# A change to a kernel

A Trainium2 kernel in Tile. Each change is traced through the code before it is run; then its result is given, and at the end why.

## The inputs

From the reference program:

~~~python
D_MODEL = 1024
BATCH = 1
SEQ = 256
DEPTH = 1
D_MIX = D_MODEL
RWKV_WIDTH = D_MIX // 2
RWKV_HEAD_DIM = 64
RWKV_HEADS = RWKV_WIDTH // RWKV_HEAD_DIM
DECAY_LORA = 64
ICLR_LORA = 64
GATE_LORA = 128
GLA_V_WIDTH = D_MIX - RWKV_WIDTH
GLA_HEADS = 4
GLA_DV = GLA_V_WIDTH // GLA_HEADS
GLA_DK = GLA_DV // 2
GLA_K_WIDTH = GLA_HEADS * GLA_DK
GLA_GATE_LORA = 16
GLA_TAU = 16.0
GLA_CHUNK = 16
N_GROUPS = 4
EXPERTS_PER_GROUP = 8
N_EXPERTS = N_GROUPS * EXPERTS_PER_GROUP
TOP_K = 2
D_EXPERT = 512
MOE_BLOCK = 128
RMS_EPS = 1e-6
RWKV_GN_EPS = 64e-5
RWKV_SPLITS = (RWKV_WIDTH, RWKV_WIDTH, RWKV_WIDTH, DECAY_LORA, DECAY_LORA, ICLR_LORA, ICLR_LORA, GATE_LORA)
GLA_SPLITS = (GLA_K_WIDTH, GLA_K_WIDTH, GLA_V_WIDTH, GLA_GATE_LORA, GLA_GATE_LORA, GLA_V_WIDTH)
RWKV_COLS = sum(RWKV_SPLITS)
D_IN_PROJ = RWKV_COLS + sum(GLA_SPLITS)
DEPTH_2 = 2
N_EVEN = (DEPTH_2 + 1) // 2
N_ODD = DEPTH_2 // 2
Q_BLOCK = 128
EPS = 1e-6
SB_HEADS = 8
SB_HEAD_DIM = 64
MLA_HEADS = 8
def setup_inputs(seed=0):
    out = dict(first_inputs(seed))
    for name, value in second_inputs(seed + 1).items():
        if name != "x":
            out[name + "_2"] = value
    return out
def setup_inputs(seed=0):
    import zlib
    import numpy as np
    out = dict(_drawn_inputs(seed))
    spreads = {}
    factors = {'rw_ln_b': 4.122,
     'moe_b_coarse': 3.5,
     'moe_b_fine': 3.016,
     'att_q_latent_norm_2': 5.425,
     'att_kv_latent_norm_2': 3.754,
     'att_q_norm_2': 3.385,
     'att_k_norm_2': 4.162,
     'ssm_norm_2': 42.958,
     'ssm_a_re_2': 200.0,
     'dffn_norm_2': 5.68,
     'moe_norm_2': 4.348,
     'ssm_a_im_2': 2.9,
     'ssm_log_dt_2': 2.913,
     'ssm_b_re_2': 2.863,
     'ssm_b_im_2': 3.255,
     'ssm_c_re_2': 2.995,
     'ssm_c_im_2': 2.827}
    for name, (base, spread) in spreads.items():
        noise = np.random.default_rng([zlib.crc32(name.encode()), seed]).standard_normal(out[name].shape)
        drawn = base * np.exp(spread * noise) if base else spread * noise
        out[name] = jnp.asarray(drawn.astype(out[name].dtype))
    for name, factor in factors.items():
        out[name] = (out[name] * factor).astype(out[name].dtype)
    return out
~~~

## The kernel

This version passes the check below. Parts that the changes do not touch are left out, as marked.

~~~python
import math
from contextlib import ExitStack
import concourse.bass as bass
import concourse.tile as tile
from concourse import _compat
from concourse import mybir
from concourse.masks import make_identity
def _quiet(msg, *args, **kwargs):
    pass
_compat.warn_once_per_call_stack = _quiet
try:
    _compat.log.warn_once_per_call_stack = _quiet
# ... lines 13 to 19 left out
OP = mybir.AluOpType
AX = mybir.AxisListType
PSUM = bass.MemoryType.PSUM
T = 256
D = 1024
RMS_EPS = 1e-6
def bc(ap, axis, n):
    a = ap.unsqueeze(axis)
    s = list(a.shape)
    s[axis] = n
    return a.to_broadcast(s)
class Kern:
# ... lines 32 to 42 left out
    def ps(self):
        return self.pp.tile([128, 512], F32, name=self.name("ps"), tag="ps")
# ... lines 45 to 59 left out
    def ahead(self, engine=None):
# ... lines 61 to 78 left out
                    hi, lo = e["parts"] = tuple(self.split_pool.tile([128, 4, 512], F32R, name=self.name(n), tag=n, bufs=self.n_split) for n in ("wh", "wl"))
# ... lines 80 to 87 left out
    def split(self, hi, lo, src, engine=None):
# ... lines 89 to 115 left out
    def by_feature(self, hT, cols, ps=None, ahead=True):
        ps = ps or [self.ps() for _ in range((len(cols) + 1) // 2)]
# ... lines 118 to 127 left out
    def by_token(self, hT, n=512):
        ps = [self.ps(), self.ps()]
# ... lines 130 to 143 left out
        self.i2 = c.tile([128, 64], F32, name="i2")
# ... lines 145 to 178 left out
        nc.gpsimd.affine_select(out=v, in_=v, pattern=[[-b, nb], [0, b]], compare_op=OP.is_ge, fill=0.0, base=0, channel_multiplier=1)
        nc.gpsimd.affine_select(out=v, in_=v, pattern=[[b, nb], [0, b]], compare_op=OP.is_ge, fill=0.0, base=b - 1, channel_multiplier=-1)
    def tri(self, out, in_, kind):
        sgn = 1 if kind[0] == "l" else -1
        self.nc.gpsimd.affine_select(out=out, in_=in_, pattern=[[sgn, in_.shape[1]]], compare_op=OP.is_gt if kind[1] == "t" else OP.is_ge,
                                     fill=0.0, base=0, channel_multiplier=-sgn)
# ... lines 185 to 190 left out
        junk = pool.tile([128, D], F32, name=self.name("junk"), tag=tag or "junk", bufs=2 if tag else 1)
# ... lines 192 to 195 left out
    def norm_T(self, pool, wvec, tag=None, between=None):
        nc = self.nc
        both = pool.tile([128, 2, 8, T], F32R, name=self.name("hT"), tag="hT", bufs=1)
        hT = [both[:, i] for i in range(2)]
        with ExitStack() as es:
            tmp = pool if tag else es.enter_context(self.tc.tile_pool(name=self.name("norm"), bufs=1, reuse_waits="tile"))
            xn = tmp.tile([128, 2, D], F32, name=self.name("xn"), tag=tag or "xn", bufs=1)
            for b in range(2):
                r = self.rstd(tmp, self.x[:, b, :], D)
                nc.vector.tensor_scalar(xn[:, b, :], self.x[:, b, :], r, None, OP.mult)
            if between:
                between()
            self.transpose_in(xn, wvec, hT)
        return hT
    def transpose_in(self, xn, wvec, parts=None, whole=None):
# ... lines 211 to 255 left out
CH = 64
NCH = 4
# ... lines 258 to 265 left out
def pe(t):
    return "pe", t, 0.15
def dve(n, k=1):
    return "dve", k * (66 + n) / 960, 0.13
def act(n, k=1):
    return "act", k * (130 + n) / 1200, 0.15
def pool(n, k=1):
    return "pool", k * (0.12 + n * 0.0022), 0.1
# ... lines 274 to 312 left out
class Mixer:
    def __init__(self, K, moe):
        self.K, self.moe = K, moe
    def masks(self, pool, tmp_pool):
        K, nc = self.K, self.K.nc
# ... lines 318 to 336 left out
        tmp = mk("mtmp", [128, 128], tmp_pool)
# ... lines 338 to 366 left out
        for c0 in (1920, 2432, 2976, 512, 0, 1024):
# ... lines 368 to 372 left out
    def run(self, more):
        K, tc = self.K, self.K.tc
        with tc.tile_pool(name="mix", bufs=1) as self.mid, tc.tile_pool(name="mix2", bufs=1) as self.late:
            with tc.tile_pool(name="front", bufs=1) as self.front:
                for nm in ("sig0", "sig1", "av0", "av1"):
                    self.cm(self.late, nm)
                K.slots(self.late, 1, 0, 4, "krk")
                K.constants(self.front)
                K.begin(0, self.front, 2)
                self.start()
                schedule(self.gla(), self.inputs())
            with tc.tile_pool(name="rec", bufs=1, reuse_waits="tile") as self.sb:
                more()
                K.begin(1)
                self.rwkv()
# ... lines 388 to 390 left out
        K, nc, a, mid, front = self.K, self.K.nc, self.K.a, self.mid, self.front
        V = K.vec
# ... lines 393 to 396 left out
        self.hT = K.norm_T(front, V["ln1_w"], "tok", between)
        K.go(1)
        self.w2, self.gz = front.tile([128, 2, 512], F32, name="w2"), front.tile([128, 2, 512], F32, name="gz")
        for i, nm in enumerate(("rw_w2", "rw_a2")):
# ... lines 401 to 426 left out
        ps = yield from self.K.by_feature(self.hT, cols)
# ... lines 428 to 430 left out
        ps = yield from self.K.by_token(self.hT)
# ... lines 432 to 434 left out
        K, nc, front = self.K, self.K.nc, self.front
# ... lines 436 to 449 left out
        K, nc, a, mid, front, V = self.K, self.K.nc, self.K.a, self.mid, self.front, self.K.vec
# ... lines 451 to 474 left out
        both = front.tile([128, 2, 2, 512], F32, name="tok", tag="tok")
# ... lines 476 to 504 left out
        for hp in range(2):
# ... lines 506 to 530 left out
        for hp in range(2):
# ... lines 532 to 539 left out
        K, nc, gp, V = self.K, self.K.nc, self.front, self.K.vec
        def need(x):
            return until(lambda: x in self.ready)
        def tile(name, shape=(128, 2, NCH, CH), pool=gp, tag=None, bufs=1):
            return pool.tile(list(shape), F32, name=K.name(name), tag=tag or name, bufs=bufs)
        def fl(t):
            return t.rearrange("p n c t -> p (n c t)")
# ... lines 547 to 569 left out
        qi, kb, qh, at = (tile(n, blk, self.late, t) for n, t in (("gqi", "sig0"), ("gkb", "sig1"), ("gqh", "av0"), ("gat", "av1")))
# ... lines 571 to 655 left out
    def tt(self, name, shape, bufs=1, tag=None):
        return self.sb.tile(shape, F32, name=self.K.name(name), tag=tag or name, bufs=bufs)
# ... lines 658 to 661 left out
        nc, sb = self.K.nc, self.sb
# ... lines 663 to 675 left out
        self.s0 = [sb.tile([128, 4, 2, CH], F32, name=f"s0{d}") for d in range(2)]
# ... lines 677 to 733 left out
        K, nc = self.K, self.K.nc
# ... lines 735 to 745 left out
        K, nc, V = self.K, self.K.nc, self.K.vec
# ... lines 747 to 761 left out
        for hp in range(2):
# ... lines 763 to 771 left out
        K, nc, V, mid = self.K, self.K.nc, self.K.vec, self.late
        c = (i, NCH - 1 - i)[d]
        def tile(name):
            return mid.tile([128, 4, CH], F32, name=K.name(name), tag=f"{name}{d}", bufs=1)
        def fl(t):
            t = t.rearrange("p n t -> p (n t)")
            return t[:, ::-1] if d else t
        cum, pex, pin, pinv, bb, kd = (tile(n) for n in ("cum", "pex", "pin", "pinv", "bb", "kd"))
# ... lines 780 to 815 left out
        K, nc = self.K, self.K.nc
# ... lines 817 to 821 left out
        def fl(t):
            return t.rearrange("p b t -> p (b t)")
# ... lines 824 to 879 left out
        K, nc = self.K, self.K.nc
# ... lines 881 to 890 left out
        def mm(lhs, rhs, out, add=None):
# ... lines 892 to 914 left out
        K, nc = self.K, self.K.nc
        i, c, ar, w1, w2, tt_ = s["i"], s["c"], s["ar"], s["w1"], s["w2"], s["tt"]
        s0 = self.s0[d]
# ... lines 918 to 970 left out
        K, nc, V = self.K, self.K.nc, self.K.vec
# ... lines 972 to 980 left out
        nc.tensor.matmul(p, K.bd64, y, start=True, stop=True)
# ... lines 982 to 987 left out
        nc.tensor.matmul(p, K.bd64, sq, start=True, stop=True)
# ... lines 989 to 1000 left out
        K, nc = self.K, self.K.nc
# ... lines 1002 to 1014 left out
        K, nc = self.K, self.K.nc
# ... lines 1016 to 1036 left out
        K, moe = self.K, self.moe
        yield from until(lambda: ("x", 0) in self.over and ("x", 1) in self.over and min(self.done["advanced"]) == NCH)
        xT = [self.mid.tile([128, D], F32, name=K.name("xT"), tag=("gate", "glaT")[b], bufs=1).rearrange("p (k t) -> p k t", k=8) if b else None for b in range(2)]
        junk = self.mid.tile([128, 2, D], F32, name="junk", tag="vbd", bufs=1)
# ... lines 1041 to 1053 left out
        for _ in range(6):
            next(last)
        for _ in lockstep(first, last):
# ... lines 1057 to 1068 left out
    nc.gpsimd.iota(t, pattern=[[-1, 8]], base=8, channel_multiplier=0, allow_small_or_imprecise_dtypes=True)
    nc.gpsimd.tensor_scalar(t, t, 1.0 / 16, None, OP.mult)
class Moe1:
# ... lines 1072 to 1075 left out
        def load(nm, e, rows, r0, n, c0=0, cols=512):
# ... lines 1077 to 1090 left out
    def __init__(self, K, sb=None):
        self.K, self.sb = K, sb
    def load_router(self):
        K, nc, a = self.K, self.K.nc, self.K.a
        P = 128
# ... lines 1096 to 1101 left out
        for nm, o, n in (("moe_b_coarse", 0, 4), ("moe_b_fine", 4, 32)):
# ... lines 1103 to 1106 left out
        self.m, self.ohg, self.f8, self.best, self.two = (
            K.const.tile([P, 2, n], F32, name=f"rt_{nm}") for nm, n in (("m", 1), ("g", 4), ("f8", 8), ("best", 8), ("two", 8)))
    def square(self, b, junk):
        K, r = self.K, self.rs[:, b:b + 1]
        K.nc.scalar.activation(junk, K.x[:, b, :], AF.Square, accum_out=r)
    def rstd(self, b):
        K, r = self.K, self.rs[:, b:b + 1]
        K.nc.scalar.activation(r, r, AF.Identity, bias=K.eps, scale=1.0 / D)
        K.nc.gpsimd.tensor_tensor(r, r, K.m_half, OP.pow)
    def turn(self, b, h, xT):
        K, nc = self.K, self.K.nc
# ... lines 1118 to 1136 left out
        co, fi, m, ohg = lg[:, 0:4], lg[:, 4:36].rearrange("p (g e) -> p g e", g=4), self.m[:, b], self.ohg[:, b]
        cand, top, own = tmp[:, 0:4], tmp[:, 4:5], tmp[:, 8:40].rearrange("p (g e) -> p g e", g=4)
        nc.vector.tensor_reduce(m, co, axis=AX.X, op=OP.max)
# ... lines 1140 to 1153 left out
    def t(self, name, shape, bufs=1, dt=F32, tag=None):
        tag = tag or name
        pool = self.sb2 if tag == "ghid" else self.sb
        return pool.tile(shape, dt, name=self.K.name(name), tag=tag, bufs=bufs)
    def route(self):
        K, nc, a, sb = self.K, self.K.nc, self.K.a, self.sb
        P = 128
        self.slot = self.t("slot", [P, self.CAP])
        nc.gpsimd.iota(self.slot, pattern=[[1, self.CAP]], base=1, channel_multiplier=0, allow_small_or_imprecise_dtypes=True)
        ones = self.t("ones", [P, P])
        nc.gpsimd.memset(ones, 1.0)
        before = self.t("before", [P, P])
# ... lines 1166 to 1182 left out
        def weights():
            co, f8, m, m1, e1 = lg[:, :, 0:4], self.f8, self.m, self.best[:, :, 0:1], self.two
# ... lines 1185 to 1211 left out
    def general(self):
        K, nc, tc, a = self.K, self.K.nc, self.K.tc, self.K.a
        idx, cnt = self.t("idx", [128, 32]), self.t("cnt", [128, 1])
        nc.gpsimd.iota(idx, pattern=[[1, 32]], base=0, channel_multiplier=0, allow_small_or_imprecise_dtypes=True)
# ... lines 1216 to 1223 left out
        with tc.If(self.n_over > 0):
            for b in range(2):
                hT = self.t("g_hT", [128, 8, 128], tag="xg")
# ... lines 1227 to 1241 left out
        K, pend = self.K, None
# ... lines 1243 to 1260 left out
        K, nc = self.K, self.K.nc
        P = 128
# ... lines 1263 to 1278 left out
        K, nc = self.K, self.K.nc
        P, g, oh = 128, s["g"], s["oh"]
# ... lines 1281 to 1290 left out
    def expert_group(self, s, beside, last):
# ... lines 1292 to 1325 left out
        hT = self.t("hidT", [P, 4, P], tag="ghid")
# ... lines 1327 to 1375 left out
class Phase:
    def __init__(self, K, sb):
        self.K, self.sb = K, sb
    def t(self, name, shape, bufs=1, dt=F32, tag=None):
        return self.sb.tile(shape, dt, name=self.K.name(name), tag=tag or name, bufs=bufs)
def out_loads(K, src, n_k):
    return [(K.w_load(src, k0, c0, 512), True) for c0 in (0, 512) for k0 in range(0, n_k, 4)]
def out_add(K, lhs, n_k):
    nc = K.nc
    for h in range(2):
        p = [K.ps() for _ in range(2)]
# ... lines 1387 to 1397 left out
def rope_table():
# ... lines 1399 to 1401 left out
    return np.concatenate([np.cos(ang), np.sin(ang)], axis=1).astype(np.float32)
class Attention(Phase):
    COLS = ((0, 512), (512, 512), (1024, 512), (1536, 416))
    @classmethod
# ... lines 1406 to 1419 stand in the diff
        for dst, src in ((lnf, row_bcast(a, "ln_f_w", D)), (self.rope, a["rope"].rearrange("(b p) f -> p b f", p=P)),
                         (self.wq, a["att_w_q_up_2"][0].rearrange("(c p) f -> p c f", p=P)), (self.wkv, a["att_w_kv_up_2"][0]),
                         (self.gq, row_bcast(a, "att_q_norm_2", 96)), (self.gk, row_bcast(a, "att_k_norm_2", 96))):
            nc.sync.dma_start(dst, src)
            yield
        ones = self.ones = t("ones", [P, P])
        nc.gpsimd.memset(ones, 1.0)
        self.after = t("after", [P, P])
        K.tri(self.after, ones, "ge")
        self.neg_s, self.neg_c = t("neg_s", [P, P]), t("neg_c", [P, 2, P])
        for m, kind in ((self.neg_s, "lt"), (self.neg_c[:, 1], "ge")):
            K.tri(m, ones, kind)
            nc.vector.tensor_scalar(m, m, 1.0, 1e30, OP.subtract, OP.mult)
        nc.gpsimd.memset(self.neg_c[:, 0], 0.0)
    def front(self, i):
        K, nc = self.K, self.K.nc
        h = slice(i * 512, (i + 1) * 512)
        for w in range(2):
            for b in range(2):
                if w:
                    nc.vector.tensor_tensor(K.x[:, b, h], K.x[:, b, h], self.lnf[:, h], OP.mult)
                nc.scalar.activation(K.ps(), K.x[:, b, h], AF.Square, accum_out=self.ss[:, w, b, i:i + 1])
    def run(self):
        K, nc, V = self.K, self.K.nc, self.K.vec
        P = 128
        ss, r = self.ss, self.r
        nc.vector.tensor_tensor(r, ss[:, :, :, 0], ss[:, :, :, 1], OP.add)
        r1, r2, q = r[:, 0], r[:, 1], self.q
        nc.vector.tensor_scalar(r1, r1, 1.0 / D, RMS_EPS, OP.mult, OP.add)
        nc.vector.reciprocal(q, r1)
        nc.vector.tensor_tensor(r2, r2, q, OP.mult)
        nc.vector.tensor_scalar(r2, r2, 1.0 / D, RMS_EPS, OP.mult, OP.add)
        nc.gpsimd.tensor_tensor(r, r, K.m_half.unsqueeze(2).to_broadcast([P, 2, 2]), OP.pow)
        nc.vector.tensor_tensor(r2, r2, r1, OP.mult)
        xn = self.t("xn", [P, 2, D], tag="kT")
        for b in range(2):
            nc.vector.tensor_scalar(xn[:, b], K.x[:, b], r2[:, b:b + 1], None, OP.mult)
        K.go()
        self.hT = [self.t(f"hT{i}", [P, 8, T], dt=F32R) for i in range(2)]
        K.transpose_in(xn, V["att_norm_2"], self.hT)
        for b in range(2):
            nc.gpsimd.tensor_scalar(K.x[:, b], K.x[:, b], r1[:, b:b + 1], None, OP.mult)
        self.kz, self.qT, self.kT = self.t("kz", [P, 4, 2, T]), self.t("qT", [P, 8, T]), self.t("kT", [P, 8, T])
        nc.gpsimd.memset(self.kz, 0.0)
        nc.gpsimd.memset(self.qT[96:128], 0.0)
        nc.gpsimd.memset(self.kT[96:128], 0.0)
        self.ready = set()
        sticks, softs = iter(range(4)), iter(range(4))
        schedule(self.latents(), self.expand(0), self.expand(1), *(self.softs(softs) for _ in range(2)), *(self.sticks(sticks) for _ in range(3)),
                 self.inputs(), self.output())
    def need(self, *xs):
        return until(lambda: all(x in self.ready for x in xs))
    def inputs(self):
        K, nc, V = self.K, self.K.nc, self.K.vec
# ... lines 1474 to 1481 left out
        for i in range(2):
            ps = yield from K.by_feature(self.hT, [0, 128, 256, 384])
            for hp in range(2):
                pv = ps[hp].rearrange("p (n t) -> p n t", n=2)
# ... lines 1486 to 1500 left out
    def latents(self):
        K, nc, V = self.K, self.K.nc, self.K.vec
# ... lines 1503 to 1506 left out
        parts = ((0, 256), (256, 128))
        yield act(384, 2)
        junk = self.t("qj", [P, 8, 96], 2, tag="lb").rearrange("p h d -> p (h d)")
# ... lines 1510 to 1530 left out
    def expand(self, b):
# ... lines 1532 to 1534 left out
        gq, gk, wq, wkv, rope, lat, latT, vm = self.gq, self.gk, self.wq, self.wkv, self.rope, self.lat, self.latT, self.vm
        def rope_apply(dst, src, b, n):
            cos, sin = (bc(rope[:, b, i * 16:i * 16 + 16], 1, n) for i in range(2))
            t1, t2 = (self.t(nm, [P, 8, 16], 2) for nm in ("rt1", "rt2"))
# ... lines 1539 to 1545 left out
        qn, junk = self.t("qn", [P, 8, 96], 2, tag="la"), self.t("qj", [P, 8, 96], 2, tag="lb")
# ... lines 1547 to 1572 left out
        for i in range(2):
# ... lines 1574 to 1576 left out
            pv = p.rearrange("p (h d) -> p h d", h=4)
# ... lines 1578 to 1580 left out
        junk = self.t("qj", [P, 8, 96], 2, tag="lb")
# ... lines 1582 to 1623 left out
    def stick(self, pr):
# ... lines 1625 to 1627 left out
        z, sp = self.t("sz", [P, 2, 384], 3), self.t("ssp", [P, 2, 384], 3)
# ... lines 1629 to 1667 left out
    def softmax(self, pr):
# ... lines 1669 to 1706 left out
        for h in range(2):
            q, hd = slice(h * 64, h * 64 + 64), 2 * pr + h
# ... lines 1709 to 1712 left out
def ffn_loads(K, experts):
    out = []
    steps = [(w, f) for w in experts for f in range(7)]
    for s in range(len(steps) + 1):
        if s < len(steps):
            (wg, wu, _), f = steps[s]
            out += [(w, k0, f * 512, 512) for w in (wg, wu) for k0 in (0, 4)]
        if s:
            (_, _, wd), f = steps[s - 1]
            out += [(wd, 4 * f, c0, 512) for c0 in (0, 512)]
    return [(K.w_load(*z), True) for z in out]
class DenseFfn(Phase):
    NF = 7
# ... lines 1726 to 1732 stand in the diff
        y = [K.ps() for _ in range(4)]
        def down(f, hid):
            for i in range(2):
                wd = K.take()[0]
                for b in range(2):
                    for j in range(4):
                        K.mm3(y[2 * b + i], [z[:, j, b * 128:(b + 1) * 128] for z in hid], [z[:, j, :] for z in wd], f == 0 and j == 0, f == self.NF - 1 and j == 3)
                if f == self.NF - 1:
                    for b in range(2):
                        o = K.x[:, b, i * 512:(i + 1) * 512]
                        nc.vector.tensor_tensor(o, o, y[2 * b + i], OP.add)
                K.done(ahead=(f < self.NF - 1 or i == 0))
        before = None
        for f in range(self.NF):
            hid = [self.t(f"hid{i}", [128, 4, T], 2, F32R) for i in range(2)]
            cols = [0, 128, 256, 384]
            pg, pu = drive(K.by_feature(hT, cols)), drive(K.by_feature(hT, cols))
            for hp in range(2):
                s = self.t("silu", [128, 512], 2)
                nc.scalar.activation(s, pg[hp], AF.Silu)
# ... lines 1753 to 1764 stand in the diff
            [(K.w_load(K.a["ssm_w_glu_2"][0], 0, c0, 512), True) for c0 in (1024, 0, 1536, 512)]
    def prepare(self, open_keep):
        K, nc, a = self.K, self.K.nc, self.K.a
        P, N = 128, self.NT
        keep = self.keep = open_keep()
        with K.tc.tile_pool(name="s5prep", bufs=1, reuse_waits="tile", side="right") as tp:
            def t(nm, shape, tag=None):
                return tp.tile(shape, F32, name=K.name("p_" + nm), tag=tag or nm, bufs=1)
            st = t("st", [N, 3, P])
            for i, nm in enumerate(("ssm_a_re_2", "ssm_a_im_2")):
                nc.sync.dma_start(st[:, i, :], bass.AP(tensor=a[nm].tensor, offset=a[nm].offset, ap=[[P, N], [1, P]]))
            ld = t("ld", [N, 2])
            nc.sync.dma_start(ld, bass.AP(tensor=a["ssm_log_dt_2"].tensor, offset=a["ssm_log_dt_2"].offset, ap=[[2, N], [1, 2]]))
            bre, bim = t("bre", [P, N, 16]), t("bim", [P, N, 16])
            for o, nm in ((bre, "ssm_b_re_2"), (bim, "ssm_b_im_2")):
                nc.sync.dma_start(o, bass.AP(tensor=a[nm].tensor, offset=a[nm].offset, ap=[[16, P], [16 * P, N], [1, 16]]))
# ... lines 1781 to 1783 left out
            for _ in range(18):
# ... lines 1785 to 1787 left out
            for i in range(3):
                nc.tensor.transpose(p[:, i * N:(i + 1) * N], st[:, i, :], K.ident[0:N, 0:N])
            prm = t("prm", [P, 3, N])
            nc.vector.tensor_copy(prm.rearrange("p i n -> p (i n)"), p[:, 0:3 * N])
            are, aim, dt = prm[:, 0], prm[:, 1], prm[:, 2]
            def tt(o, x, y, op):
                nc.vector.tensor_tensor(o, x, y, op)
            def cmul(o, x, y, tmp):
                tt(o[0], x[0], y[0], OP.mult)
                yield
                tt(tmp, x[1], y[1], OP.mult)
                yield
                tt(o[0], o[0], tmp, OP.subtract)
                yield
                tt(o[1], x[0], y[1], OP.mult)
                yield
                tt(tmp, x[1], y[0], OP.mult)
                yield
                tt(o[1], o[1], tmp, OP.add)
                yield
# ... lines 1808 to 1811 left out
            mag, th = t("mag", [P, N]), t("th", [P, N])
# ... lines 1813 to 1817 left out
            tt(th, aim, dt, OP.mult)
            def reduce(x, tmp):
                nc.vector.tensor_scalar(tmp, x, 1.0 / (2 * math.pi), 12582912.0, OP.mult, OP.add)
                nc.vector.tensor_scalar(tmp, tmp, -12582912.0, None, OP.add)
                for c in (6.28125, 2 * math.pi - 6.28125):
                    nc.vector.scalar_tensor_tensor(x, tmp, -c, x, OP.mult, OP.add)
                nc.vector.tensor_scalar(x, x, 3.1415925, -3.1415925, OP.min, OP.max)
            def cos_sin(co, si, x, tmp):
                nc.scalar.activation(si, x, AF.Sin)
                yield
                nc.scalar.activation(tmp, x, AF.Sin, scale=0.5)
                yield
                tt(tmp, tmp, tmp, OP.mult)
                yield
                nc.vector.tensor_scalar(co, tmp, -2.0, 1.0, OP.mult, OP.add)
                yield
# ... lines 1834 to 1845 stand in the diff
            tt(ph, bc(th[:, :], 2, CH), bc(j[:, :], 1, N), OP.mult)
            yield
# ... lines 1848 to 1861 stand in the diff
            yield
            tt(den, are, are, OP.mult)
            yield
            tt(tmp, aim, aim, OP.mult)
            yield
            tt(den, den, tmp, OP.add)
            yield
            nc.vector.reciprocal(den, den)
            yield
            nc.vector.tensor_scalar(aim, aim, -1.0, None, OP.mult)
# ... lines 1872 to 1886 stand in the diff
                for i in range(4):
                    nc.tensor.transpose(p[:, i * P:(i + 1) * P], cx[:, i].rearrange("p h n -> p (h n)"), K.ident)
                pv = p.rearrange("p (i h c) -> p i h c", h=2, c=16)
                for h in range(2):
# ... lines 1891 to 2027 stand in the diff
        K.split(self.yT[0][:, q, :], self.yT[1][:, q, :], o)
        self.ready.add(q)
    def glu(self):
        K, nc = self.K, self.K.nc
        P = 128
        for i in range(2):
            ps = [[K.ps() for _ in range(2)] for _ in range(2)]
# ... lines 2035 to 2047 left out
            else:
                for p in ps:
                    w = K.take()[0]
                    for k in range(4):
                        yield pe(1.3)
# ... lines 2053 to 2059 stand in the diff
                nc.vector.scalar_tensor_tensor(s, s, 1.0, ps[1][b], OP.add, OP.mult)
                o = K.x[:, b, i * 512:(i + 1) * 512]
                nc.vector.scalar_tensor_tensor(o, s, 0.5, o, OP.mult, OP.add)
class Moe2(Phase):
# ... lines 2064 to 2071 left out
    def loads(cls, K):
# ... lines 2073 to 2077 left out
        def load(nm, e, k0, c0, n):
            def fn(t):
                w = expert(nm, e)[:, k0 * 128:(k0 + 4 // n) * 128, c0 * 512:(c0 + n) * 512].rearrange("e (c p) f -> p (e c) f", p=128)
# ... lines 2081 to 2083 left out
        def rows(e, c0, n, h):
            def fn(t):
                w = expert("down", e)[:, c0 * 512:(c0 + n) * 512].rearrange("e (p q) c -> p (e q) c", q=4 * n)
# ... lines 2087 to 2090 left out
        for s in range(len(steps) + 1):
            if s < len(steps):
                e, c0, n = steps[s]
# ... lines 2094 to 2103 left out
    def route(self):
        K, nc, a, sb = self.K, self.K.nc, self.K.a, self.sb
# ... lines 2106 to 2202 left out
    def general(self):
# ... lines 2204 to 2210 left out
        with tc.If(self.n_over > 0):
            for b in range(2):
                xw, hT = self.t("g_xn", [128, D], 2, tag="xg"), self.t("g_hT", [128, 8, 128], 2, tag="hid")
# ... lines 2214 to 2266 left out
    def gather(self, e):
# ... lines 2268 to 2276 left out
        xs = [self.t("xs", [P, 512], 2) for _ in range(2)]
# ... lines 2278 to 2399 left out
def body(ctx, tc, a, out, dbg=None):
    K = Kern(ctx, tc, a)
    nc = K.nc
    def show(nm):
        if dbg is not None and nm in dbg:
            nc.scalar.dma_start(dbg[nm].rearrange("(b p) d -> p b d", p=128), K.x)
    def pool(name, side=None):
        return tc.tile_pool(name=name, bufs=1, reuse_waits="tile", side=side)
    K.plan([Mixer.loads(K), Mixer.out_loads(K) + Moe1.loads(K), Attention.loads(K), DenseFfn.loads(K) + S5.loads(K) + Moe2.loads(K)])
    for b in range(2):
        nc.sync.dma_start(K.x[:, b], a["x"][0, b * 128:(b + 1) * 128])
    moe, extra, keep = Moe1(K), ExitStack(), ExitStack()
    def more():
        moe.load_router()
        K.slots(extra.enter_context(pool("extra1", "right")), 4, 1, 6)
    Mixer(K, moe).run(more)
    show("x1")
    with pool("moe1") as moe.sb, pool("ring1") as rp, pool("moe1b") as moe.sb2, pool("ring1b") as rp2:
        K.slots(extra.enter_context(pool("extra2", "right")), 2, 1, 2)
        K.slots(rp2, 4, 1)
        K.slots(rp, 9, 1)
# ... lines 2421 to 2431 stand in the diff
            K.begin(2, rp, 2)
            att.sb = sp
            att.run()
            show("x3")
        with ExitStack() as rest:
            rp = rest.enter_context(pool("ring3"))
            K.slots(rp, 3, 3)
# ... lines 2439 to 2450 stand in the diff
            K.slots(sp, 5, 3)
            K.parts_as_slots(3)
            moe.sb = sp
# ... lines 2454 to 2456 left out
def kernel(**inputs):
# ... lines 2458 to 2462 left out
    for name, v in list(inputs.items()) + [("rope", rope_table())]:
# ... lines 2464 to 2466 left out
    out = nc.dram_tensor("out_0_dram", (1, T, D), F32, kind="ExternalOutput").ap()
    with tile.TileContext(nc) as tc, ExitStack() as ctx:
        ctx.enter_context(tc.manual_schedule())
# ... lines 2470 to 2472 left out
~~~

## The check

Each version is built for the chip and then run in the instruction-level simulator with its race detector on. The run must end, and the outputs must be finite and agree with the reference within bounds. A version can fail by a data race, a semaphore race, a deadlock, NaN or inf, wrong values, a read of memory that it has not written, or a refusal by the build. The simulator fills memory that was never written with NaN and refuses most reads of bytes that still belong to an earlier tile. Tile gives a tile its slot at its first write; tiles of one tag take their slots in the order in which the code first writes them, while other ready work may be reordered; a deadlock over slots is found when the kernel is built.

## Change 1, to the kernel above

~~~diff
--- before.py
+++ after.py
@@ -1406,14 +1406,14 @@
     def loads(cls, K):
         w = K.a["att_w_in_2"][0]
         return [(K.w_load(w, k0, c0, n), True) for c0, n in (cls.COLS[3],) + cls.COLS[:3] for k0 in (0, 4)] + out_loads(K, K.a["att_w_out_2"][0], 8)
-    def prepare(self, open_pool):
+    def prepare(self, open_pool, open_front):
         K, nc, a = self.K, self.K.nc, self.K.a
         P = 128
-        keep = open_pool()
+        keep, early = open_pool(), open_front()
         def t(name, shape):
             return keep.tile(shape, F32, name="att_" + name)
         self.ss, self.r, self.q = t("nss", [P, 2, 2, 2]), t("nr", [P, 2, 2]), t("nq", [P, 2])
-        lnf, self.rope = t("lnf", [P, D]), t("rope", [P, 2, 32])
+        lnf, self.rope = early.tile([P, D], F32, name="att_lnf"), t("rope", [P, 2, 32])
         self.wq, self.wkv = t("wq", [P, 2, 768]), t("wkv", [P, 1024])
         self.gq, self.gk = t("gq", [P, 96]), t("gk", [P, 96])
         self.lnf = lnf
@@ -1726,7 +1726,7 @@
     @classmethod
     def loads(cls, K):
         return ffn_loads(K, [tuple(K.a[f"dffn_w_{n}_2"][0] for n in ("gate", "up", "down"))])
-    def run(self):
+    def run(self, beside):
         K, nc = self.K, self.K.nc
         hT = K.norm_T(self.sb, K.vec["dffn_norm_2"], "xn")
         K.go()
@@ -1753,12 +1753,16 @@
                 nc.vector.tensor_tensor(s, s, pu[hp], OP.mult)
                 hi, lo = (z[:, 2 * hp:2 * hp + 2].rearrange("p n t -> p (n t)") for z in hid)
                 K.split(hi, lo, s)
+            for _ in range(3):
+                next(beside, None)
             if before is not None:
                 down(*before)
             before = (f, hid)
+        for _ in beside:
+            pass
         down(*before)
 class S5(Phase):
-    NT = 16
+    NT, L = 16, 4
     @staticmethod
     def loads(K):
         return [(K.w_load(K.a["ssm_w_in_2"][0], k0, 0, 512), True) for k0 in (0, 4)] + \
@@ -1834,12 +1838,14 @@
             tmp = t("tmp", [P, N])
             yield
             reduce(th, tmp)
-            lam = t("lam", [P, 2, N])
+            lam = self.lam = keep.tile([P, 2, N], F32, name="s5lam")
             yield
             yield from cos_sin(lam[:, 0], lam[:, 1], th, tmp)
             tt(lam, lam, bc(mag[:, :], 1, 2), OP.mult)
             j = t("j", [P, CH])
-            nc.gpsimd.iota(j, pattern=[[2, CH]], base=2, channel_multiplier=0, allow_small_or_imprecise_dtypes=True)
+            nc.gpsimd.iota(j, pattern=[[1, CH]], base=1, channel_multiplier=0, allow_small_or_imprecise_dtypes=True)
+            nc.vector.tensor_scalar(th, th, float(self.L), None, OP.mult)
+            reduce(th, tmp)
             ph, t2 = t("ph", [P, N, CH]), t("t2", [P, N, CH])
             self.cos, self.sin = keep.tile([P, N, CH], F32, name="s5cos"), keep.tile([P, N, CH], F32, name="s5sin")
             yield
@@ -1848,14 +1854,10 @@
             reduce(ph, t2)
             yield
             yield from cos_sin(self.cos, self.sin, ph, t2)
-            self.rho, self.turn = keep.tile([P, N], F32, name="s5rho"), keep.tile([P, 2, 2, N], F32, name="s5turn")
+            self.rho = keep.tile([P, N], F32, name="s5rho")
             tt(self.rho, mag, mag, OP.mult)
             yield
-            tt(self.turn[:, 0], bc(self.rho, 1, 2), bc(self.cos[:, :, CH - 1], 1, 2), OP.mult)
-            yield
-            tt(self.turn[:, 1, 1], self.rho, self.sin[:, :, CH - 1], OP.mult)
-            yield
-            nc.vector.tensor_scalar(self.turn[:, 1, 0], self.turn[:, 1, 1], -1.0, None, OP.mult)
+            tt(self.rho, self.rho, self.rho, OP.mult)
             one, den, co = t("one", [P, N]), t("den", [P, N]), t("co", [P, 2, N])
             yield
             nc.vector.tensor_scalar(one, lam[:, 0], -1.0, None, OP.add)
@@ -1872,15 +1874,13 @@
             yield
             yield from cmul((co[:, 0], co[:, 1]), (one, lam[:, 1]), (are, aim), tmp)
             tt(co, co, bc(den[:, :], 1, 2), OP.mult)
-            bb, t3 = t("bb", [P, 2, 2, N, 16], "ph"), t("t3", [P, N, 16], "t2")
+            L = self.L
             def wide(x):
                 return [bc(x[:, r], 2, 16) for r in range(2)]
             yield
-            yield from cmul((bb[:, 1, 0], bb[:, 1, 1]), (bre, bim), wide(co), t3)
-            yield from cmul((bb[:, 0, 0], bb[:, 0, 1]), (bb[:, 1, 0], bb[:, 1, 1]), wide(lam), t3)
-            cc = self.cc = keep.tile([P, 4, N, 16], F32, name="s5cc")
+            cc = self.cc = keep.tile([P, 2, N, 16], F32, name="s5cc")
             for r, cn in enumerate(cns):
-                cx = t("cx", [P, 4, 2, 64])
+                cx = t("cx", [P, 4, 2, 64], "t2")
                 nc.gpsimd.tensor_copy(cx, bc(cn[:, :, :], 2, 2))
                 yield
                 p = K.ps()
@@ -1891,137 +1891,143 @@
                     q = slice(h * 64, h * 64 + 64)
                     nc.scalar.activation(cc[q, r], pv[q, :, h, :], AF.Copy, scale=(1.0, -1.0)[r])
                 yield
-            lre, lim = wide(lam)
-            tt(cc[:, 2], cc[:, 0], lre, OP.mult)
-            yield
-            tt(t3, cc[:, 1], lim, OP.mult)
-            yield
-            tt(cc[:, 2], cc[:, 2], t3, OP.add)
-            yield
-            tt(cc[:, 3], cc[:, 1], lre, OP.mult)
-            yield
-            tt(t3, cc[:, 0], lim, OP.mult)
-            yield
-            tt(cc[:, 3], cc[:, 3], t3, OP.subtract)
+            t3 = t("t3", [P, N, 16], "t2")
             gm = t("gm", [P, 2])
             nc.gpsimd.memset(gm, 0.0)
             for g in range(2):
                 nc.gpsimd.memset(gm[g * 64:g * 64 + 64, g:g + 1], 1.0)
-            self.bT = keep.tile([P, 4, 2, 2, P], F32, name="s5bT")
-            self.cb = keep.tile([P, 4, 16], F32, name="s5cb")
-            for q in range(4):
-                for x in range(2):
-                    yield
+            self.bT = keep.tile([P, 4, L, 2, P], F32, name="s5bT")
+            self.cb = keep.tile([P, 4, L - 1, 16], F32, name="s5cb")
+            two = t("bb", [P, 2, 2, N, 16], "ph")
+            for x in range(L - 1, -1, -1):
+                bb, l = two[:, x % 2], L - 1 - x
+                yield from cmul((bb[:, 0], bb[:, 1]), (two[:, 1 - x % 2, 0], two[:, 1 - x % 2, 1]) if l else (bre, bim), wide(lam) if l else wide(co), t3)
+                for q in range(4):
                     p, exs = K.ps(), []
                     for r in range(2):
                         ex = tp.tile([P, 4, 2, 16], F32, name=K.name("p_ex"), tag="ex", bufs=2)
                         for g in range(2):
-                            nc.vector.tensor_scalar(ex[:, :, g, :], bb[:, x, r, 4 * q:4 * q + 4, :], gm[:, g:g + 1], None, OP.mult)
+                            nc.vector.tensor_scalar(ex[:, :, g, :], bb[:, r, 4 * q:4 * q + 4, :], gm[:, g:g + 1], None, OP.mult)
                         nc.tensor.transpose(p[:, r * P:(r + 1) * P], ex.rearrange("p i g c -> p (i g c)"), K.ident)
                         exs.append(ex)
                     nc.scalar.activation(self.bT[:, q, x].rearrange("p r n -> p (r n)"), p[:, 0:2 * P], AF.Copy)
-                p = K.ps()
-                for i in range(4):
-                    for r, ex in enumerate(exs):
-                        nc.tensor.matmul(p[32 * i:32 * i + 32, 0:16], ex[:, i].rearrange("p g c -> p (g c)"), cc[:, r, 4 * q + i, :], start=(r == 0), stop=(r == 1))
-                nc.scalar.activation(self.cb[:, q], p[:, 0:16], AF.Copy)
+                    if x:
+                        o = p[:, 2 * P:2 * P + 16]
+                        for i in range(4):
+                            for r, ex in enumerate(exs):
+                                nc.tensor.matmul(o[32 * i:32 * i + 32], ex[:, i].rearrange("p g c -> p (g c)"), cc[:, r, 4 * q + i, :], start=(r == 0), stop=(r == 1))
+                        nc.scalar.activation(self.cb[:, q, l], o, AF.Copy)
+                    yield
             yield
             self.gm = keep.tile([P, 2], F32, name="s5gm")
             nc.gpsimd.tensor_copy(self.gm, gm)
+    def matrices(self, pool, tp):
+        K, nc = self.K, self.K.nc
+        P, N, L = 128, self.NT, self.L
+        cT = self.cT = pool.tile([P, 2 * L, N, 2, 16], F32, name="s5cT")
+        own = self.own = pool.tile([P, 4 * (L - 1), 8, 16], F32, name="s5own")
+        powers, tmp = tp.tile([P, 2, 2, N, 16], F32, name="s5cl"), tp.tile([P, N, 16], F32, name="s5ct")
+        lre, lim = (bc(self.lam[:, r], 2, 16) for r in range(2))
+        c = self.cc
+        def tt(o, x, y, op):
+            nc.vector.tensor_tensor(o, x, y, op)
+        for x in range(L):
+            if x:
+                o = powers[:, x % 2]
+                for r, op in ((0, OP.add), (1, OP.subtract)):
+                    tt(o[:, r], c[:, r], lre, OP.mult)
+                    tt(tmp, c[:, 1 - r], lim, OP.mult)
+                    tt(o[:, r], o[:, r], tmp, op)
+                    yield
+                c = o
+            for r in range(2):
+                for h in range(2):
+                    nc.gpsimd.tensor_scalar(cT[:, 2 * x + r, :, h, :], c[:, r], self.gm[:, h:h + 1], None, OP.mult)
+                yield
+        for i in range(4):
+            o = own[:, (L - 1) * i:(L - 1) * (i + 1)]
+            nc.gpsimd.tensor_copy(o, bc(self.cb[:, i], 2, 8))
+            for sgn in (1, -1):
+                nc.gpsimd.affine_select(out=o, in_=o, pattern=[[0, L - 1], [-16 * sgn, 8], [0, 16]], compare_op=OP.is_ge, fill=0.0,
+                                        base=0 if sgn > 0 else 15, channel_multiplier=sgn)
+            yield
     def run(self):
         K, nc, V = self.K, self.K.nc, self.K.vec
         P, N = 128, self.NT
-        hT = K.norm_T(self.sb, V["ssm_norm_2"], "X")
+        hT = K.norm_T(self.sb, V["ssm_norm_2"], "uz")
         K.ahead()
-        self.uz = self.t("uz", [P, 4, 4, 2, P])
+        L, NB = self.L, T // self.L
+        self.rhos = self.t("rhos", [P, N, NB], tag="junk")
+        nc.gpsimd.tensor_copy(self.rhos, bc(self.rho, 2, NB))
+        nc.gpsimd.memset(self.rhos[:, :, 0:1], 0.0)
+        self.uz = self.t("uz", [P, 2, 4, L, NB])
         nc.gpsimd.memset(self.uz, 0.0)
-        self.rhos = self.t("rhos", [P, N, CH], tag="junk")
-        nc.gpsimd.tensor_copy(self.rhos, bc(self.rho, 2, CH))
-        nc.gpsimd.memset(self.rhos[:, :, 0:1], 0.0)
-        self.cT = self.t("cT", [P, 4, N, 2, 16])
-        for h in range(2):
-            nc.gpsimd.tensor_scalar(self.cT[:, :, :, h, :], self.cc, self.gm[:, h:h + 1], None, OP.mult)
-        self.own = self.t("own", [P, 4, 8, 16])
-        nc.gpsimd.tensor_copy(self.own, bc(self.cb[:, :, :], 2, 8))
-        for sgn in (1, -1):
-            nc.gpsimd.affine_select(out=self.own, in_=self.own, pattern=[[0, 4], [-16 * sgn, 8], [0, 16]], compare_op=OP.is_ge, fill=0.0,
-                                    base=0 if sgn > 0 else 15, channel_multiplier=sgn)
-        self.u = self.t("u", [P, 4, 2, P])
+        self.u = self.t("u", [P, 4, L, NB])
         ps = drive(K.by_feature(hT, [0, 128, 256, 384], ahead=False))
-        pv = [p.rearrange("p (n t j) -> p n j t", n=2, j=2) for p in ps]
         for hp in range(2):
-            for i in range(4):
-                q, o = slice(32 * i, 32 * i + 32), self.uz[:, i, 2 * hp:2 * hp + 2]
-                if i % 2:
-                    nc.vector.tensor_copy(o[q], pv[hp][q])
-                else:
-                    nc.scalar.activation(o[q], pv[hp][q], AF.Copy)
-        for hp in range(2):
-            nc.scalar.activation(self.u[:, 2 * hp:2 * hp + 2], pv[hp], AF.Copy)
-        self.f = self.t("f", [P, 2, 2, N, CH], tag="hT")
-        self.X = self.t("X", [P, 2, 2, 4, P + 1])
+            o, p = self.u[:, 2 * hp:2 * hp + 2], ps[hp].rearrange("p (n t j) -> p n j t", n=2, j=L)
+            if hp:
+                nc.vector.tensor_copy(o, p)
+            else:
+                nc.scalar.activation(o, p, AF.Copy)
+        both, n = self.t("fX", [P, 2 * N * NB + 16 * (NB + 1)], tag="hT"), 2 * N * NB
+        self.f = both[:, 0:n].rearrange("p (r n t) -> p r n t", r=2, n=N)
+        self.X = both[:, n:].rearrange("p (q r i t) -> p q r i t", q=2, r=2, i=4)
         nc.gpsimd.memset(self.X[:, :, :, :, 0:1], 0.0)
         self.yT = [self.t(f"yT{i}", [P, 4, T], dt=F32R) for i in range(2)]
         self.ready = {("in", -1), ("out", -2), ("out", -1)}
         schedule(self.glu(), *(self.block(q) for q in (1, 2, 3, 0)))
     def block(self, q):
         K, nc, V = self.K, self.K.nc, self.K.vec
-        P = 128
+        P, L, NB = 128, self.L, T // self.L
         f, u, pairs = self.f, self.u, slice(4 * q, 4 * q + 4)
         yield from until(lambda: ("in", q - 1) in self.ready and ("out", q - 2) in self.ready)
-        for i2 in (0, 2):
-            yield pe(1.75)
-            p, n = K.ps(), slice(4 * q + i2, 4 * q + i2 + 2)
-            for i in range(2):
-                for r in range(2):
-                    c0 = (2 * i + r) * P
-                    for x in range(2):
-                        nc.tensor.matmul(p[:, c0:c0 + P], self.bT[:, q, x, r], self.uz[:, i2 + i, q, x], start=(x == 0), stop=(x == 1))
-            pc, sn = (self.t(nm, [P, 2, 2, 2, CH], 4) for nm in ("pc", "sn"))
-            for o, table in ((pc, self.cos), (sn, self.sin)):
-                yield dve(512)
-                nc.vector.tensor_tensor(o.rearrange("p i r c t -> p i (r c) t"), p.rearrange("p (i x t) -> p i x t", i=2, x=4), bc(table[:, n], 2, 4), OP.mult)
-            for r, op in ((0, OP.add), (1, OP.subtract)):
-                yield pool(256)
-                nc.gpsimd.tensor_tensor(f[:, r, :, n].rearrange("p c i t -> p i c t"), pc[:, :, r], sn[:, :, 1 - r], op)
+        uz = self.uz[:, q % 2]
+        yield act(256, 4)
+        for i in range(4):
+            z = slice(32 * i, 32 * i + 32)
+            nc.scalar.activation(uz[z, i], u[z, q], AF.Copy)
+        yield pe(3.4)
+        p = K.ps()
+        pv = p.rearrange("p (i r t) -> p i r t", i=4, r=2)
+        for r in range(2):
+            for x in range(L):
+                nc.tensor.matmul(pv[:, :, r], self.bT[:, q, x, r], uz[:, :, x], start=(x == 0), stop=(x == L - 1))
+        pc, sn = (self.t(nm, [P, 4, 2, NB], 2) for nm in ("pc", "sn"))
+        for o, table in ((pc, self.cos), (sn, self.sin)):
+            yield dve(512)
+            nc.vector.tensor_tensor(o, pv, bc(table[:, pairs], 2, 2), OP.mult)
+        for r, op in ((0, OP.add), (1, OP.subtract)):
+            yield pool(256)
+            nc.gpsimd.tensor_tensor(f[:, r, pairs], pc[:, :, r], sn[:, :, 1 - r], op)
         self.ready.add(("in", q))
-        def fl(x):
-            return x.rearrange("p n t -> p (n t)")
-        for c in range(2):
-            if c:
-                g = f[:, :, 0, pairs, CH - 1]
-                t0, t1 = (self.t(nm, [P, 2, 4], 2) for nm in ("ct0", "ct1"))
-                yield dve(100, 4)
-                nc.vector.tensor_tensor(t0, g, self.turn[:, 0, :, pairs], OP.mult)
-                nc.vector.tensor_tensor(t1, g[:, ::-1], self.turn[:, 1, :, pairs], OP.mult)
-                for z in (t0, t1):
-                    nc.vector.tensor_tensor(f[:, :, 1, pairs, 0], f[:, :, 1, pairs, 0], z, OP.add)
-            for r in range(2):
-                yield dve(256)
-                nc.vector.tensor_tensor_scan(fl(f[:, r, c, pairs]), fl(self.rhos[:, pairs]), fl(f[:, r, c, pairs]), 0.0, op0=OP.mult, op1=OP.add)
+        for r in range(2):
+            yield dve(256)
+            g = f[:, r, pairs].rearrange("p n t -> p (n t)")
+            nc.vector.tensor_tensor_scan(g, self.rhos[:, pairs].rearrange("p n t -> p (n t)"), g, 0.0, op0=OP.mult, op1=OP.add)
         X = self.X[:, q % 2]
+        pc, sn = (self.t(nm, [P, 2, 4, NB], 2, tag=tag) for nm, tag in (("xc", "pc"), ("xs", "sn")))
+        for o, table in ((pc, self.cos), (sn, self.sin)):
+            yield dve(512)
+            nc.vector.tensor_tensor(o, f[:, :, pairs], bc(table[:, pairs], 1, 2), OP.mult)
         for r, op in ((0, OP.subtract), (1, OP.add)):
-            parts = []
-            for j, table in enumerate((self.cos, self.sin) if r == 0 else (self.sin, self.cos)):
-                o = self.t(("xc", "xs")[j], [P, 4, 2, CH], 4, tag=("pc", "sn")[j])
-                yield dve(512)
-                nc.vector.tensor_tensor(o, f[:, j, :, pairs].rearrange("p c i t -> p i c t"), bc(table[:, pairs], 2, 2), OP.mult)
-                parts.append(o)
             on_dve = q == 3 and r == 1
-            yield dve(512) if on_dve else pool(512)
-            (nc.vector if on_dve else nc.gpsimd).tensor_tensor(X[:, r, :, 1:P + 1].rearrange("p i (c t) -> p i c t", c=2), *parts, op)
+            yield dve(256) if on_dve else pool(256)
+            (nc.vector if on_dve else nc.gpsimd).tensor_tensor(X[:, r, :, 1:NB + 1], pc[:, r], sn[:, 1 - r], op)
         self.ready.add(("out", q))
-        yield pe(1.5)
-        py = K.ps()[:, 0:T].rearrange("p (x t) -> p x t", x=2)
-        nc.tensor.matmul(py[:, 0], self.own[:, q].rearrange("p g c -> p (g c)"), u[:, q, 0], start=True, stop=False)
+        yield pe(1.6)
+        py = K.ps()[:, 0:T].rearrange("p (x t) -> p x t", x=L)
+        for l in range(L - 1):
+            nc.tensor.matmul(py[:, l:L - 1], self.own[:, (L - 1) * q + l].rearrange("p g c -> p (g c)"), u[:, q, 0:L - 1 - l], start=(l == 0), stop=False)
         for r in range(2):
-            for x in range(2):
+            for x in range(L):
                 for i in range(4):
-                    w = self.cT[:, (2, 0)[x] + r, 4 * q + i].rearrange("p h c -> p (h c)")
-                    nc.tensor.matmul(py[32 * i:32 * i + 32, x], w, X[:, r, i, x:x + P], start=False, stop=(r == 1 and x == 1))
+                    w = self.cT[:, 2 * ((x + 1) % L) + r, 4 * q + i].rearrange("p h c -> p (h c)")
+                    s0 = x // (L - 1)
+                    nc.tensor.matmul(py[32 * i:32 * i + 32, x], w, X[:, r, i, s0:s0 + NB], start=False, stop=(r == 1 and x == L - 1))
         o = self.t("yo", [P, T])
         yield dve(T)
-        nc.vector.scalar_tensor_tensor(o.rearrange("p (j x) -> p x j", x=2), u[:, q], V["ssm_d_2"][:, q:q + 1], py, OP.mult, OP.add)
+        nc.vector.scalar_tensor_tensor(o.rearrange("p (j x) -> p x j", x=L), u[:, q], V["ssm_d_2"][:, q:q + 1], py, OP.mult, OP.add)
         yield act(T)
         nc.scalar.activation(o, o, AF.Gelu_apprx_tanh)
         yield act(T)
@@ -2053,7 +2059,7 @@
                         add(p, w, k)
                     K.done(ahead=False)
             for b in range(2):
-                s = self.t("sg", [P, 512], 4, tag="pc")
+                s = self.t("sg", [P, 512], 2, tag=("pc", "sn")[b])
                 yield act(512)
                 nc.scalar.activation(s, ps[0][b], AF.Tanh, scale=0.5)
                 yield dve(512, 2)
@@ -2421,11 +2427,12 @@
         K.ahead()
         moe.route()
         s5 = S5(K, None)
-        att, consts = Attention(K, None), ExitStack()
+        att, consts, early = Attention(K, None), ExitStack(), ExitStack()
         def beside():
             yield from s5.prepare(lambda: (extra.close(), keep.enter_context(pool("keep", "right")))[1])
-            yield from att.prepare(lambda: consts.enter_context(pool("consts", "right")))
+            yield from att.prepare(*(lambda z=z, nm=nm: z.enter_context(pool(nm, "right")) for z, nm in ((consts, "consts"), (early, "early"))))
         moe.experts(beside(), att.front)
+        early.close()
         show("x2")
     with keep:
         with pool("att") as sp, pool("ring2") as rp, consts:
@@ -2439,12 +2446,13 @@
             K.begin(3, rp, 3)
             moe = Moe2(K, None)
             moe.load_router(rp)
-            with pool("ffn") as sp:
-                DenseFfn(K, sp).run()
-            show("x4")
-            with pool("s5") as sp:
-                s5.sb = sp
-                s5.run()
+            with pool("s5mats") as mats:
+                with pool("ffn") as sp:
+                    DenseFfn(K, sp).run(s5.matrices(mats, sp))
+                show("x4")
+                with pool("s5") as sp:
+                    s5.sb = sp
+                    s5.run()
             show("x5")
             keep.close()
             sp = rest.enter_context(pool("moe2"))
~~~

### Trace

1. Hunks in order.
- `Attention.prepare`: takes a second pool opener; `att_lnf` (4096 B per partition) moves from "consts" to a new right-side pool "early".
- `DenseFfn.run(beside)`: pulls a generator three times per `f`, then drains it.
- `S5.prepare`: block length 2 becomes `L = 4`; `lam` moves to `keep`; `turn` goes; `cc` halves; `bT` becomes [P,4,4,2,P], `cb` [P,4,3,16]; `cx` and `t3` share tag "t2", `two` has tag "ph".
- `S5.matrices`: new, builds `cT` and `own` during the dense FFN.
- `S5.run` and `block`: `uz` shrinks to two halves, `f` and `X` share one tile of tag "hT", "pc" and "sn" drop to 2 buffers.
- `glu`: `sg` alternates tags "pc" and "sn".
- `body`: opens "early" and "s5mats", closes "early" after the experts.

2. Pool order on the right side. `keep, early = open_pool(), open_front()` opens consts, then early, above keep, after s5prep has closed. `early.close()` removes the top one. The lambdas bind `z=z, nm=nm`, so each enters its own stack. Is `lnf` read after the close? Its printed reader is `front`, passed as `att.front` into `moe.experts`, which returns first; `Attention.run` uses `K.x`, `ss`, `r` and `q`. The body of `experts` is left out, so how it paces the generator is not shown.

3. Recurrence tables. The blocked state should decay by lam^4. `rho` is mag·mag, then squared, giving mag^4. `th` is multiplied by 4.0 after `lam` has been formed from it, then reduced again. `j` is 1..64, so `ph` stays within about 201 before `reduce`, smaller than the old range. `tmp` is free there, since `cos_sin` has finished with it.

4. Powers of B. Trip x=3: l=0, `two[:, 1]` = co·b. Trip x=2: writes `two[:, 0]` from `two[:, 1]`, times lam. Trip x=1: back to half 1. Trip x=0: half 0, lam^3. So `bT[:, q, x]` carries lam^(3-x), as the block-end state requires. Overwriting half 1 at x=1 follows reads of x=3's `ex` inputs in the same tile, which Tile orders. Sizes: `two` is 1024 floats against `ph` 1024; `cx` 512 and `t3` 256 against `t2` 1024. Does any "t2" tile deadlock with one buffer? `t2` ends with `cos_sin(self.cos, ...)`, the two `cx` end at their transposes, and `t3` is first written after them.

5. PSUM in that loop. Transposes fill columns 0:256; the lag product goes to 256:272 of the same bank. Does `start=(r == 0)` destroy the transposes? The Trainium skill's PSUM page says `first_mm` clears bits, not data, and the `bT` copy is issued before these matmuls. Each `i` writes its own quadrant and closes its pair before another group opens there. ScalarE and TensorE touching one bank are serialised by Tile. Only x=3,2,1 store `cb`, l=0,1,2: three entries, matching L-1.

6. `matrices`. `cc[0]` is Re C and `cc[1]` is -Im C. C·lam gives c0·lre + c1·lim, and c1·lre - c0·lim: the ADD and SUBTRACT in the loop. Halves alternate 1, 0, 1, so no source is overwritten while read by its successor. The generator has 2 + 4·3 + 4 = 18 yields against 21 pulls, and the drain covers any rest. `cb`, `cc`, `gm` and `lam` were all written into `keep` earlier. The affine bounds keep p in [16g, 16g+15] for each of three lags.

7. `S5.run` tiles. xn [128,2,1024] is 2048 floats, and so is `uz` [P,2,4,4,64]. `fX` is 2048 + 1040 = 3088 floats against hT's 4096. `fX` is first written by the memset of column 0 of `X`, after every hT matmul has been issued; `f` is written by GpSimd before the scan. `u` is filled for all four q from the two PSUM tiles, with [P,2,4,64] views on both sides.

8. `block` input, q=0. `uz[z, i]` copies only 32 partitions, leaving the memset zeros elsewhere. `pv` is 4·2·64 = 512, one bank. r=0: start at x=0, stop at x=3. r=1's start clears the bank's bits, but r=0's accumulation has ended. The rotation signs: f_r = vr·cos + vi·sin, f_i = vi·cos - vr·sin. One scan over 4·64 suffices, because `rhos` is zero at each t=0. The return rotation is cos/sin with subtract, then add: correct.

9. Output accumulation. own l=0 writes columns 0:192 with start; l=1 adds to 64:192; l=2 to 128:192. Columns 192:256 (x=3) have no start: do they add to stale data? l=0's start covered all four quadrants and the whole bank, so those bits are clear and the first r=0 write overwrites; r=1 adds. Weights `(x + 1) % 4` give lam^1,2,3 on the previous X (s0=0) and lam^0 on the current X (s0=1). The mathematics holds.

10. Two buffers of "pc". Block q+1 starts after ("in", q), when pc of q has been read; q+2 also needs ("out", q), after xc of q has been read. At most two tiles are live, and slots come from a free pool. `sg` follows the sum over all four q, so block tiles are finished. In `X`, q+2 overwrites the half that q's py reads, and ("out", q) is added before those matmuls; yet q+2 must pass its copies, matmuls, five or more DVE steps and pool steps first, while q has only one yield left.

11. Space. keep changes by +8192 - 2048 + 512 - 256 + 128 = +6528 B. The new FFN set: 16384 + 8192 + 4096 + 128 + 16384 + 4096 + 22528 + 5120 = 76928, plus 6528 = 83456. The old s5 pool under the same ring: 16384 + 8256 + 16384 + 4096 + 8192 + 2048 + 4096 + 8192 + 16384 + 128 + 128 + 1024 = 85312. So it fits. New s5 is smaller still. Attention gains 6528 - 4096 = 2432 B, and s5prep time gains about 4.4 KB; those totals cannot be formed from the printed lines.

12. Weighing: no certain fault appears. The riskiest new access is the startless x=3 column of `py`, closed by `start=(l == 0)` over the whole bank. Remaining doubt lies in attention's and the preparation's unseen space totals and in the hidden pacing of `experts`. The forecast is a pass.

Verdict before the run: it passes the check (chance of passing: 78 in 100).

### Result

The version passed the check. It also gave the right result on a Trainium2 chip.

## Why change 1 passed

A near version failed with a data race:

~~~text
PsumBankConflict: PSUM bank conflict (core 0): PE WRITE(ps_1517_9250) and the earlier PE WRITE(ps_1517_9250) both use PSUM bank 4, partitions 0-31, and nothing orders them: the earlier instruction is PE instruction #4992 and engine PE is only synchronized with PE instructions through #4967. PSUM collision: two Tensor Engine matmuls from different row tiles (stationary operands at SBUF partitions 0 and 32, tiling mode 32x128) write the same PSUM bank quadrant (partitions 0-127 and 0-127) without ordering. The PE array runs different row tiles of one tiling mode concurrently; on trn2 this is NRT error 1004 (PSUM_COLLISION) at 4 or more fp32 columns per matmul and silently wrong sums at 1-2 col [cut]
~~~

From that version to this one (the hunks that bear on the fault; 4 others are left out):

~~~diff
--- before.py
+++ after.py
@@ -1961,4 +1961,6 @@
         nc.gpsimd.tensor_copy(self.rhos, bc(self.rho, 2, NB))
         nc.gpsimd.memset(self.rhos[:, :, 0:1], 0.0)
+        self.uz = self.t("uz", [P, 2, 4, L, NB])
+        nc.gpsimd.memset(self.uz, 0.0)
         self.u = self.t("u", [P, 4, L, NB])
         ps = drive(K.by_feature(hT, [0, 128, 256, 384], ahead=False))
@@ -1980,13 +1983,16 @@
         f, u, pairs = self.f, self.u, slice(4 * q, 4 * q + 4)
         yield from until(lambda: ("in", q - 1) in self.ready and ("out", q - 2) in self.ready)
-        yield pe(1.0)
+        uz = self.uz[:, q % 2]
+        yield act(256, 4)
+        for i in range(4):
+            z = slice(32 * i, 32 * i + 32)
+            nc.scalar.activation(uz[z, i], u[z, q], AF.Copy)
+        yield pe(3.4)
         p = K.ps()
         pv = p.rearrange("p (i r t) -> p i r t", i=4, r=2)
         for r in range(2):
             for x in range(L):
-                for i in range(4):
-                    z = slice(32 * i, 32 * i + 32)
-                    nc.tensor.matmul(pv[:, i, r], self.bT[z, q, x, r], u[z, q, x], start=(x == 0), stop=(x == L - 1))
-        pc, sn = (self.t(nm, [P, 4, 2, NB], b) for nm, b in (("pc", 4), ("sn", 2)))
+                nc.tensor.matmul(pv[:, :, r], self.bT[:, q, x, r], uz[:, :, x], start=(x == 0), stop=(x == L - 1))
+        pc, sn = (self.t(nm, [P, 4, 2, NB], 2) for nm in ("pc", "sn"))
         for o, table in ((pc, self.cos), (sn, self.sin)):
             yield dve(512)
~~~

The easiest place to break was the input product in `block`. All of q's `pv` is one 512-column fp32 bank. The line that keeps it right is `nc.tensor.matmul(pv[:, :, r], self.bT[:, q, x, r], uz[:, :, x], ...)`: both operands start at partition 0 and use all 128, so every write comes from one row tile. The four i-blocks stay apart because `uz[z, i]` receives only its 32 partitions and the memset zeros the rest.

The near version separated them by slicing the operands instead: `self.bT[z, q, x, r], u[z, q, x]`, with `z` starting at 0, 32, 64 and 96. Those are different row tiles writing 64-column pieces of one bank on all quadrants. The message's "stationary operands at SBUF partitions 0 and 32" is likely i = 0 against i = 1. The deciding rule is on the PSUM skill page and in the message: different row tiles of one tiling mode may not write one bank × quadrant unordered.

By the PSUM page, and not run, that loop order also had each i's `start` clear its predecessors' bits, so i = 0 to 2 would lose their x = 0 term. The new matmul covers all i and finishes r = 0 before r = 1 starts.

The trace in hindsight. The forecast was right. Step 8 decided most: it saw the zero-padded `uz`, the single full bank and r = 0 ending before r = 1. It did not ask which row tiles write that bank, the risk the near run exposed, and step 12 ranked the startless `py` column first instead. That column is sound.

Recounted: 18 yields, 83456 and 85312 bytes, +6528 on keep, 3088 floats in `fX`; Step 10 rested partly on a guess about the unseen scheduler for the reuse of `X`, and its `sg` remark on left-out `glu` lines. Steps 2 and 11 left `experts` pacing and two space totals open; the result settles these for this build.

To carry over. When a change packs several blocks into one PSUM bank, check the start partitions of each matmul's stationary and moving operands: slices at 0, 32, 64 and 96 are different row tiles and, in one tiling mode, may not write one bank × quadrant unordered. Zero-padding to all 128 partitions keeps them on one row tile.
